# A change to a kernel

A Trainium2 kernel in raw Bass. Each change is traced through the code before it is run; then its result is given, and at the end why.

## The inputs

From the reference program:

~~~python
D_MODEL = 1024
BATCH = 1
SEQ = 1024
DEPTH = 2
GRID_W = 64
CTX_LEN = 256
HEAD_DIM = 64
ROPE_THETA = 10000.0
NORM_EPS = 1e-6
Q_BLOCK = 128
MIX_WIDTH = D_MODEL
A_HEADS = (MIX_WIDTH // 2) // (2 * HEAD_DIM)
A_QK = A_HEADS * 2 * HEAD_DIM
A_VDIM = 2 * HEAD_DIM
A_WIDTH = A_HEADS * A_VDIM
B_HEADS = (MIX_WIDTH // 2) // HEAD_DIM
B_WIDTH = B_HEADS * HEAD_DIM
NA_ROWS = 8
NA_COLS = 16
EVEN_IN = 2 * A_QK + A_WIDTH + 3 * B_WIDTH
C_HEADS = (MIX_WIDTH // 2) // HEAD_DIM
C_KV_HEADS = 2
C_REP = C_HEADS // C_KV_HEADS
C_Q = C_HEADS * HEAD_DIM
C_KV = C_KV_HEADS * HEAD_DIM
WINDOW = 128
D_HEADDIM = 64
D_INNER = MIX_WIDTH // 2
D_HEADS = D_INNER // D_HEADDIM
D_GROUPS = 2
D_HPG = D_HEADS // D_GROUPS
D_STATE = 128
D_CONV = 5
D_XBC = D_INNER + 2 * D_GROUPS * D_STATE
SSD_CHUNK = 128
ODD_IN = C_Q + 2 * C_KV + D_XBC + D_INNER + 2 * D_HEADS
N_EXPERTS = 16
EXPERT_FF = D_MODEL
CAPACITY_FACTOR = 2
~~~

The reference program's inputs, by name, type and shape:

~~~text
x: float32 [1, 1024, 1024]
c: float32 [1, 1024]
ctx: float32 [1, 256, 1024]
c_ctx: float32 [1024]
l0_w_mod: float32 [1024, 6144]
l0_b_mod: float32 [6144]
l0_g_pre_mix: float32 [1024]
l0_g_post_mix: float32 [1024]
l0_g_pre_ffn: float32 [1024]
l0_g_post_ffn: float32 [1024]
l0_w_in: float32 [1024, 3072]
l0_w_out: float32 [1024, 1024]
l0_lam_q1: float32 [64]
l0_lam_k1: float32 [64]
l0_lam_q2: float32 [64]
l0_lam_k2: float32 [64]
l0_subln_g: float32 [128]
l0_rpb: float32 [8, 15, 31]
l0_w_router: float32 [1024, 16]
l0_w_gate: float32 [16, 1024, 1024]
l0_w_up: float32 [16, 1024, 1024]
l0_w_down: float32 [16, 1024, 1024]
l1_w_mod: float32 [1024, 6144]
l1_b_mod: float32 [6144]
l1_g_pre_mix: float32 [1024]
l1_g_post_mix: float32 [1024]
l1_g_pre_ffn: float32 [1024]
l1_g_post_ffn: float32 [1024]
l1_w_in: float32 [1024, 2320]
l1_w_out: float32 [1024, 1024]
l1_sinks: float32 [8]
l1_conv_w: float32 [5, 1, 1024]
l1_conv_b: float32 [1024]
l1_a_log_f: float32 [8]
l1_a_log_b: float32 [8]
l1_dt_bias_f: float32 [8]
l1_dt_bias_b: float32 [8]
l1_d_skip: float32 [8]
l1_gnorm_g: float32 [512]
l1_w_router: float32 [1024, 16]
l1_w_gate: float32 [16, 1024, 1024]
l1_w_up: float32 [16, 1024, 1024]
l1_w_down: float32 [16, 1024, 1024]
~~~

## The kernel

This version passes the check below. Parts that the changes do not touch are left out, as marked.

~~~python
from contextlib import ExitStack
import math
import concourse.bass as bass
from concourse import mybir
F32 = mybir.dt.float32
I32 = mybir.dt.int32
U32 = mybir.dt.uint32
ALU = mybir.AluOpType
ACT = mybir.ActivationFunctionType
AX = mybir.AxisListType
P = 128
BANK = 512
D = 1024
KD = D // P
SEQ, CTX = 1024, 256
NTX, NTC = SEQ // P, CTX // P
# ... lines 17 to 22 left out
HD = 64
START = 1
SCALE = HD ** -0.5
class Signals:
# ... lines 27 to 29 left out
    def new(self):
        self.count += 1
        return self.stack.enter_context(self.nc.semaphore(f"signal{self.count}"))
# ... lines 33 to 47 left out
class Stage:
# ... lines 49 to 53 left out
    def sb(self, name, shape, dt=F32):
        return self.stack.enter_context(self.nc.sbuf_tensor(f"{self.name}_{name}", shape, dt))
    def ps(self, name, shape, dt=F32):
        return self.stack.enter_context(self.nc.psum_tensor(f"{self.name}_{name}_ps", shape, dt))
    def sem(self, name):
        s = Stage.signals.take()
        self.sems.append(s)
        return s
    def renew(self, sp):
        Stage.signals.renew(sp)
    def pool_sem(self, K, name):
        return K.stack.enter_context(self.nc.semaphore(f"{self.name}_{name}"))
# ... lines 66 to 69 left out
class Ahead:
    def __init__(self, nc, K, name, side=None):
        self.nc, self.K, self.name, self.side, self.stack = nc, K, name, side, ExitStack()
    def __enter__(self):
        return self
    def sb(self, name, shape, dt=F32):
        return self.stack.enter_context(self.nc.sbuf_tensor(f"{self.name}_{name}", shape, dt, side=self.side))
    def sem(self, name):
        return Stage.signals.take()
# ... lines 79 to 83 left out
        self.eng, self.sem, self.before, self.base, self.n = eng, sem, 0, 0, 0
# ... lines 85 to 89 left out
        self.before, self.n, self.per = self.before + self.n, 0, per
# ... lines 91 to 109 left out
class FirstLoads(Ahead):
    SLOTS = 4
# ... lines 112 to 139 left out
class RestOfModulation:
    SLOTS = 4
    def __init__(self, nc, st, K, rest, accs, name="mod", places=None, w_in=None):
# ... lines 143 to 148 left out
        self.bias = st.sb(name + "_bias", [P, len(rest), BANK])
# ... lines 150 to 158 left out
        for a, (_, b_mod, _) in enumerate(self.rest):
# ... lines 160 to 171 left out
    def add_bias(self, dve, a, j):
# ... lines 173 to 175 left out
        self.nc.vector.tensor_tensor(self.rows[strip(j), a, :], self.accs[a % len(self.accs)][strip(j), :], self.bias[strip(j), a, :], ALU.add).then_inc(self.added, 1)
# ... lines 177 to 197 left out
class AttentionAhead(Ahead):
    PREP = [(which, list(range(j, min(j + 4, NT)))) for which in range(2) for j in range(0, NT, 4)]
    def __init__(self, nc, K, proj, rope, subln_g, lam_vectors):
        super().__init__(nc, K, "attn_a_ahead", side="right")
        sb, sem = self.sb, self.sem
# ... lines 203 to 207 left out
        self.rope_in, self.const_in, self.rope_done, self.t_done, self.t_out, self.dve_step, self.pool_step = (sem(n) for n in (
# ... lines 209 to 211 left out
    def load_constants(self, eng):
# ... lines 213 to 215 left out
        for j, vec in enumerate(self.lam_vectors):
            eng.dma_start(self.lv[:, j, :], vec.rearrange("(a n) -> a n", a=1).broadcast_to([P, HD])).then_inc(self.const_in, 16)
# ... lines 218 to 230 left out
    def turn(self, pe, T, at):
        which, tiles = self.PREP[at]
        rotated, raw = ((self.qr, self.q), (self.kr, self.k))[which]
        pe.wait_ge(self.rope_done, START + 2)
        if at >= 2:
            pe.wait_ge(self.t_out, START + at - 1)
# ... lines 237 to 239 left out
    def turned(self, act, T, at):
        which, tiles = self.PREP[at]
        act.wait_ge(self.t_done, START + at + 1)
        to = (self.qT, self.kT)[which][0][:, tiles[0] * P:(tiles[-1] + 1) * P]
        self.nc.scalar.activation(to, T[at % 2][:, 0:len(tiles), :].rearrange("p a b -> p (a b)"), ACT.Copy,
                                  scale=SCALE if which == 0 else 1.0).then_inc(self.t_out, 1)
def project(nc, K, begun, following, res, mod, w_in, proj, window_bias):
    ROUNDS = w_in.shape[1] // BANK
    SLOTS, ORDER, PAIRS = FirstLoads.SLOTS, FirstLoads.ORDER, FirstLoads.HALF
# ... lines 249 to 253 left out
    with Stage(nc, "proj0") as st:
# ... lines 255 to 263 left out
        gate, bias, cond_rows = K.gate, ob[:, 1, 0], ob[:, 1, 1]
# ... lines 265 to 267 left out
        T = tp[0]
# ... lines 269 to 276 left out
        copied = st.pool_sem(K, "copied")
# ... lines 278 to 286 left out
        with nc.Block() as block:
# ... lines 288 to 307 left out
            def _(pool):
# ... lines 309 to 313 left out
                for first, source in ((0, begun.sources[0]), (SEQ, begun.sources[1])):
                    pool.dma_start(res[first:first + source.shape[0], :], source).then_inc(copied, 16)
# ... lines 316 to 318 left out
                pool.wait_ge(copied, 32)
            @block.scalar
            def _(act):
                def evacuate(i):
                    cond = ORDER[i] // NTX
                    act.wait_ge(tp_done, START + i + 1)
                    for k in range(HALF, KD):
                        a = nc.scalar.activation(hT[:, k, ORDER[i] * P:(ORDER[i] + 1) * P], tp[i % 2][1][:, k - HALF, :], ACT.Identity,
                                                 bias=shift[:, cond, k:k + 1], scale=gain[:, cond, k:k + 1])
                    a.then_inc(ha_done, 1)
                def normed(i):
                    s = i % SLOTS
                    act.wait_ge(xt_in[s], START + 16 * (i // SLOTS + 1))
                    nc.scalar.activation(sq[:], xt[:, s], ACT.Square, scale=D ** -0.5, accum_out=ms[:, i:i + 1]).then_inc(ms_done, 1)
# ... lines 333 to 338 left out
                    nc.scalar.activation(xn[:, i % 2], xt[:, s], ACT.Copy, scale=ms[:, i:i + 1]).then_inc(xn_done, 1)
                def keep(b):
                    act.wait_ge(mm_done, START + b * STEPS + 1)
                    after(act, dve_out, 3 * b)
                    nc.scalar.activation(kept[:, 0], X[b % 2][:, left], ACT.Copy).then_inc(act_out, 1)
                    act.wait_ge(mm_done, START + b * STEPS + 2)
                    nc.scalar.activation(kept[:, 1], Z[:, left], ACT.Copy).then_inc(act_out, 1)
                    act.wait_ge(mm_done, START + b * STEPS + 3)
                    nc.scalar.activation(kept[:, 2], X[b % 2][:, left], ACT.Copy).then_inc(act_out, 1)
                def last_quarter(b):
# ... lines 349 to 352 left out
                    nc.scalar.activation(ob[:, b % 2, 1, left], X[b % 2][:, left], ACT.Copy).then_inc(act_out, 1)
# ... lines 354 to 358 left out
                for j in range(GROUPS):
                    act.dma_start(bias[strip(j), :], begun.b_mod[j * BANK:(j + 1) * BANK].rearrange("(a n) -> a n", a=1).broadcast_to([2, BANK])).then_inc(bias_in, 16)
# ... lines 361 to 474 left out
            def _(dve):
# ... lines 476 to 519 left out
                nc.vector.memset(bias, 0.0).then_inc(cleared, 1)
# ... lines 521 to 528 left out
                nc.vector.tensor_tensor(cond_rows, acc[:], bias, ALU.add).then_inc(cond_rows_done, 1)
# ... lines 530 to 557 left out
class Constants:
    def __init__(self, nc, stack):
        self.stack = stack
        self.ident = stack.enter_context(nc.sbuf_tensor("ident", [P, P], F32))
        self.neg_half = stack.enter_context(nc.sbuf_tensor("neg_half", [P, 16], F32))
        self.gate = stack.enter_context(nc.sbuf_tensor("cond_gate", [P, 2, KD], F32))
        self.eps = stack.enter_context(nc.sbuf_tensor("eps", [P, 16], F32))
        with Stage(nc, "const") as st:
            filled = st.sem("filled")
            with nc.Block() as block:
                @block.gpsimd
                def _(pool):
                    nc.gpsimd.memset(self.neg_half[:], -0.5).then_inc(filled, 1)
                    nc.gpsimd.memset(self.eps[:], EPS).then_inc(filled, 1)
                    nc.gpsimd.memset(self.ident[:], 0.0).then_inc(filled, 1)
# ... lines 573 to 576 left out
def rotate_pairs(eng, link, src, dst, cos, sin, t1, t2):
    pair = src[:, 0:NTX, :].rearrange("p t (n two) -> p t n two", two=2)
# ... lines 579 to 585 left out
def differential_attention(nc, K, first, following, proj, layer_idx, out, rest):
    H = 4
    V0 = 2 * BANK
    LAM_INIT = 0.8 - 0.6 * math.exp(-0.3 * layer_idx)
    ITEMS = H * NT
    AHEAD = 3
    SLOTS = 3
# ... lines 593 to 597 left out
    def rounds(t):
        first, n = (0, NT) if t < NTX else (NTX, NTC)
        return [list(range(j, min(j + 4, first + n))) for j in range(first, first + n, 4)]
    PREP = first.PREP
# ... lines 602 to 604 left out
    chunk_at, turn_at = [0], [len(PREP)]
# ... lines 606 to 608 left out
    with Stage(nc, "attn_a") as st:
# ... lines 610 to 617 left out
        aT = st.sb("aT", [P, NT, P])
# ... lines 619 to 624 left out
        nmx = st.sb("nmx", [P, SLOTS, 2])
# ... lines 626 to 628 left out
        S = [[st.ps(f"s{s}{m}", [P, BANK]) for m in range(2)] for s in range(2)]
        T = [st.ps(f"t{s}", [P, 4, P]) for s in range(2)]
        O = st.ps("o", [P, BANK])
        const_in, rope_done, t_done, t_out, q_in, k_in = first.const_in, first.rope_done, first.t_done, first.t_out, first.q_in, first.k_in
        (s_done, r_done, c_done, a_done, o_done, o_out, lam_sum, lam_exp, dve_step, pool_step) = (st.sem(n) for n in (
            "s_done r_done c_done a_done o_done o_out lam_sum lam_exp dve_step pool_step").split())
        v_in = [st.sem(f"v_in{s}") for s in range(2)]
        copied = [st.sem(f"copied{m}") for m in range(2)]
# ... lines 637 to 641 left out
        with nc.Block() as block:
            @block.sync
            def _(sp):
                def load_qk(h):
                    if h >= 2:
                        sp.wait_ge(t_done, START + turn_at[(h - 2) * NT + len(PREP) + 1])
                    first.load_qk(sp, h)
                def load_v(h):
                    if h >= 2:
                        sp.wait_ge(o_done, START + (h - 1) * NT)
# ... lines 652 to 666 left out
            def _(pool):
                link = Link(pool, pool_step)
                def rotate(h, sources):
                    s = h % 2
                    for src, dst, loaded in sources:
                        pool.wait_ge(loaded[s], START + 16 * (h // 2 + 1))
                        pool.wait_ge(t_done, START + turn_at[(h - 1) * NT] if h >= 2 else START + len(PREP))
                        rotate_pairs(nc.gpsimd, link, src[s], dst, cos, sin, t1, t2)
                        pool.sem_inc(rope_done, 1)
                def normalise(h, first=0, end=NT):
                    s, n = h % 2, end - first
                    part = ob[:, s, first:end]
                    pool.wait_ge(o_out, START + h * NT + end)
# ... lines 680 to 697 left out
            def _(act):
                act.wait_ge(lam_sum, START + 1)
                nc.scalar.activation(ls[:], ls[:], ACT.Exp).then_inc(lam_exp, 1)
                def prep_out(h, which, tiles, at):
# ... lines 702 to 704 left out
                    nc.scalar.activation(to, T[at % 2][:, 0:len(tiles), :].rearrange("p a b -> p (a b)"), ACT.Copy,
                                         scale=SCALE if which == 0 else 1.0).then_inc(t_out, 1)
                def exp(n, m):
                    s, w = n % SLOTS, keys(n % NT)[1]
                    act.wait_ge(copied[m], START + chunk_at[n + 1])
                    if n >= SLOTS:
                        act.wait_ge(c_done, START + n - SLOTS + 1)
                    nc.scalar.activation(e[:, s, m, 0:w], e[:, s, m, 0:w], ACT.Exp, bias=nmx[:, s, m:m + 1], scale=-1.0,
                                         accum_out=sums[:, s, m:m + 1]).then_inc(exp_done[m], 1)
                def transposed(n, j):
                    tiles, at = rounds(n % NT)[j], turn_at[n] + j
                    act.wait_ge(t_done, START + at + 1)
                    nc.scalar.activation(aT[:, tiles[0]:tiles[-1] + 1, :], T[at % 2][:, 0:len(tiles), :], ACT.Copy).then_inc(t_out, 1)
                def output(n):
                    h, t = divmod(n, NT)
                    act.wait_ge(o_done, START + n + 1)
# ... lines 721 to 724 left out
                    nc.scalar.activation(sq[:, n % 2], O[:, 0:P], ACT.Square, scale=r[:, n % 4, 0:1],
                                         accum_out=ms[:, h % 2, t:t + 1]).then_inc(o_out, 1)
# ... lines 727 to 751 left out
            def _(dve):
# ... lines 753 to 759 left out
                def copy(n, j, m):
# ... lines 761 to 763 left out
                    if j >= 1:
                        dve.wait_ge(copied[m], START + i)
                    elif n >= SLOTS:
                        dve.wait_ge(a_done, START + n - SLOTS + 1)
                    nc.vector.tensor_scalar(e[:, s, m, c:c + w], S[i % 2][m][:, 0:w], -1.0, nmx[:, s, m:m + 1] if j else None,
                                            ALU.mult, ALU.min, accum_out=nmx[:, s, m:m + 1]).then_inc(copied[m], 1)
                def reciprocals(n):
                    for m in range(2):
                        dve.wait_ge(exp_done[m], START + n + 1)
                    if n >= 4:
                        dve.wait_ge(o_out, START + n - 3)
# ... lines 775 to 779 left out
                def combine(n):
# ... lines 781 to 783 left out
                    if n >= 2:
                        dve.wait_ge(t_done, START + turn_at[n - 2] + len(rounds((n - 2) % NT)))
# ... lines 786 to 814 left out
            def _(pe):
                def prepare(h, which, tiles, at):
# ... lines 817 to 823 left out
                    pe.wait_ge(t_out, START + at - 1)
# ... lines 825 to 827 left out
                def score(n, j):
                    h, t = divmod(n, NT)
                    i, first, (c, w) = chunk_at[n] + j, keys(t)[0], chunks(t)[j]
                    if j == 0:
                        pe.wait_ge(t_out, START + (turn_at[(h - 1) * NT + len(PREP) + 1] if h else len(PREP)))
                    if i >= 2:
                        for m in range(2):
                            pe.wait_ge(copied[m], START + i - 1)
# ... lines 836 to 839 left out
                def turn_round(n, j):
# ... lines 841 to 843 left out
                    pe.wait_ge(t_out, START + at - 1)
# ... lines 845 to 848 left out
                def weigh_values(n, j):
# ... lines 850 to 852 left out
                    pe.wait_ge(t_out, START + turn_at[n] + j + 1)
                    if j == 0 and n >= 1:
                        pe.wait_ge(o_out, START + n)
                    last = rounds(t)[-1][-1]
                    for kt in rounds(t)[j]:
                        mm = nc.tensor.matmul(O[:, 0:P], aT[:, kt, :], v[:, h % 2, kt, :], start=(kt * P == keys(t)[0]), stop=(kt == last))
                    if kt == last:
                        mm.then_inc(o_done, 1)
# ... lines 861 to 884 left out
class WindowBias:
# ... lines 886 to 894 left out
    def spread(self, sp):
# ... lines 896 to 898 left out
        for h in range(8):
            last = 1 if h == 7 else 0
            sp.dma_start(table[:, h * 15 * LINE:(h + 1) * 15 * LINE + last], zeros[:, 0:15 * LINE + last]).then_inc(self.cleared, 16)
# ... lines 902 to 941 left out
class BandAhead(Ahead):
# ... lines 943 to 947 left out
    def load_qk(self, sp):
        for h2 in range(2):
            sp.dma_start(self.q[:, 0:NTX, h2 * HD:(h2 + 1) * HD], self.rows[:, 0:NTX, h2 * 4 * HD:(h2 * 4 + 1) * HD]).then_inc(self.q_in, 16)
        sp.dma_start(self.k[:], self.rows[:, :, BANK:BANK + P]).then_inc(self.k_in, 16)
class MixAhead(Ahead):
# ... lines 953 to 961 left out
    def load_chunk(self, eng, k, to, done):
        if k in self.from_rows or self.from_turned[0]:
            eng.dma_start(to[:], self.w_out[k * P:(k + 1) * P, :]).then_inc(done, 16)
        else:
            for m in range(2):
                first = (m * 4 + k) * HD
                eng.dma_start(to[m * HD:(m + 1) * HD, :], self.w_out[first:first + HD, :]).then_inc(done, 16)
# ... lines 969 to 971 left out
def local_attention(nc, K, kind, proj, lines=None, sinks=None, first=None, following=None):
    near = kind == "near"
    PAIRS = 4
    NL = 5 if near else 3
    W = NL * P + CTX
    NQ = NT if near else NTX
    ITEMS = PAIRS * NQ
    AHEAD = 3
    SLOTS = 4
    CLASSES = 5 if near else 3
    HEADS = 2 if near else 1
# ... lines 983 to 988 stand in the diff
        if t >= NTX:
            return 0
        return {0: 0, 1: 1, 6: 3, 7: 4}.get(t, 2) if near else {0: 0, 7: 2}.get(t, 1)
    def span(t):
# ... lines 993 to 998 stand in the diff
        ctx = max(c, NL * P)
        return local + ([(ctx, SEQ + ctx - NL * P, c + w - ctx)] if c + w > ctx else [])
# ... lines 1001 to 1008 stand in the diff
    PREP = Q_PREP + K_PREP if near else Q_PREP
    FIRST = [] if near else Q_PREP + K_PREP
    def tile(n):
        return (n + NTX) % NQ if near else n % NQ
    def prep_of(n):
        i, t = divmod(n, NQ)
        return [PREP[t - 1]] if i + 1 < PAIRS and 1 <= t <= len(PREP) else []
    chunk_at, turn_at = [0], [len(FIRST)]
    for n in range(ITEMS):
        chunk_at.append(chunk_at[n] + len(chunks(tile(n))))
        turn_at.append(turn_at[n] + len(rounds(tile(n))) + len(prep_of(n)))
    def prepared(i):
        return turn_at[(i - 1) * NQ + len(PREP) + 1] if i else len(FIRST)
    def turned_by(engine, at):
        return (at + 1 - engine) // 2
    with Stage(nc, "attn_" + kind) as st:
        v = st.sb("v", [P, BUFS, NT, P])
        if near:
            q, k = [first.q, st.sb("q", [P, NT, P])], [first.k, st.sb("k", [P, NT, P])]
            qT, kT = [first.qT, st.sb("qT", [P, ROWS])], [first.kT, st.sb("kT", [P, ROWS])]
        else:
            q, k = [first.q, st.sb("q1", [P, NT, P])], [first.k]
# ... lines 1031 to 1052 stand in the diff
        rows = proj.rearrange("(t p) n -> p t n", p=P)
        if near:
            bias_in = [[st.sem(f"bias_in{s}{cls}") for cls in range(CLASSES)] for s in range(2)]
            PARTS = [(h2, cls, a) for h2 in range(2) for cls in range(CLASSES) for a in range(2)]
        else:
            sunk = st.sem("sunk")
            sink = st.sb("sink", [P, 2, PAIRS])
            nsink = st.sb("nsink", [P, 2, PAIRS])
# ... lines 1061 to 1065 left out
        def outside(eng, link, engine, s):
            for cls in range(CLASSES):
                for a in range(2):
                    at = bias_rows(cls, a)[0]
                    for x, y in ((0, at * GRID), ((at + 8) * GRID, NL * P)):
                        if y > x:
                            link(engine.memset(bias[a * GRID:(a + 1) * GRID, s, :, cls, x:y], NEG))
        def bias_parts(eng, i, parts):
            s = i % 2
            for h2, cls, a in parts:
                at, rel = bias_rows(cls, a)
                first = (i * 2 * 15 + h2 * 15 + rel) * GRID
                eng.dma_start(bias[a * GRID:(a + 1) * GRID, s, h2, cls, at * GRID:(at + 8) * GRID],
                              lines[:, first:first + 8 * GRID]).then_inc(bias_in[s][cls], 16)
        with nc.Block() as block:
            @block.sync
            def _(sp):
                def load_qk(i):
                    s = i % 2
                    if i >= (3 if near else 2):
                        sp.wait_ge(t_done, START + prepared(i - 2))
                    if near:
                        sp.dma_start(q[s][:], rows[:, :, Q0 + i * P:Q0 + (i + 1) * P]).then_inc(q_in[s], 16)
                        sp.dma_start(k[s][:], rows[:, :, K0 + i * P:K0 + (i + 1) * P]).then_inc(k_in[s], 16)
                    else:
                        for h2 in range(2):
                            at = Q0 + (h2 * PAIRS + i) * HD
                            sp.dma_start(q[s][:, 0:NQ, h2 * HD:(h2 + 1) * HD], rows[:, 0:NQ, at:at + HD]).then_inc(q_in[s], 16)
                def load_bias(i):
                    if i >= 2:
                        for m in range(2):
                            sp.wait_ge(copied[m], START + chunk_at[(i - 1) * NQ])
                    bias_parts(sp, i, PARTS if i else PARTS[:len(PARTS) // 2])
                def load_v(i):
                    if i >= 2:
                        sp.wait_ge(o_done, START + (i - 1) * NQ)
# ... lines 1102 to 1122 left out
            def _(pool):
                link = Link(pool, pool_step)
                if near:
                    for s in range(2):
                        link(nc.gpsimd.memset(bias[:, s, :, :, NL * P:W], 0.0))
# ... lines 1128 to 1130 left out
                else:
                    link(nc.gpsimd.memset(bias[:], 0.0))
                    def after_query(cls, c):
                        link(nc.gpsimd.affine_select(out=bias[:, 0, 0, cls, c * P:(c + 1) * P], in_=bias[:, 0, 0, cls, c * P:(c + 1) * P],
                                                     compare_op=ALU.is_ge, fill=NEG, base=0, pattern=[[-1, P]], channel_multiplier=1))
                    def before_query(cls, c):
                        link(nc.gpsimd.affine_select(out=bias[:, 0, 0, cls, c * P:(c + 1) * P], in_=bias[:, 0, 0, cls, c * P:(c + 1) * P],
                                                     compare_op=ALU.is_ge, fill=NEG, base=0, pattern=[[1, P]], channel_multiplier=-1))
                    after_query(0, 1)
                    link(nc.gpsimd.memset(bias[:, 0, 0, 0, 2 * P:3 * P], NEG))
                    before_query(1, 0)
                    after_query(1, 2)
                    link(nc.gpsimd.memset(bias[:, 0, 0, 2, 0:P], NEG))
# ... lines 1144 to 1152 left out
                    for n in range(ITEMS):
                        sink_column(n)
            def copy_turned(eng, at, to, tiles, scale):
                here = T[at % 3][:, 0:tiles, :].rearrange("p a b -> p (a b)")
                if at % 2 == 0:
                    eng.wait_ge(t_done, START + at + 1)
                    nc.scalar.activation(to, here, ACT.Copy, scale=scale).then_inc(t_out[0], 1)
                else:
                    eng.wait_ge(t_done, START + at + 1)
                    nc.vector.tensor_scalar(to, here, scale, None, ALU.mult).then_inc(t_out[1], 1)
            def prep_out(eng, i, which, tiles, at):
                to = (qT[i % 2], kT[i % BUFS])[which][:, tiles[0] * P:(tiles[-1] + 1) * P]
                copy_turned(eng, at, to, len(tiles), SCALE if which == 0 else 1.0)
# ... lines 1166 to 1171 stand in the diff
                def exp(n, m):
                    s, (first, end) = n % SLOTS, span(tile(n))
                    act.wait_ge(copied[m], START + chunk_at[n + 1])
                    if n >= SLOTS:
                        act.wait_ge(r_done, START + n - SLOTS + 1)
                    if not near:
                        act.wait_ge(sunk, START + n + 1)
# ... lines 1179 to 1189 stand in the diff
                    if at % 2 == 0:
                        prep_out(act, 0, which, tiles, at)
                for n in range(AHEAD - 1):
                    exp(n, 0)
                    exp(n, 1)
# ... lines 1195 to 1202 stand in the diff
                            turned(act, n, j)
                    if waiting:
                        exp(ahead, waiting.pop(0))
                    if 3 in mine:
                        turned(act, n, 3)
                    for m in waiting:
                        exp(ahead, m)
                    for which, tiles in prep_of(n):
# ... lines 1211 to 1217 stand in the diff
                def scores(n, j, m):
                    s, (c, w) = n % SLOTS, chunks(tile(n))[j]
                    i, pair = chunk_at[n] + j, n // NQ
                    dve.wait_ge(s_done, START + i + 1)
                    if n % NQ == 0 and j == 0 and m == 0 and pair < (2 if near else PAIRS):
                        dve.wait_ge(ready, START + (1, 3)[pair] if near else START + 1)
                    if near and tile(n) in (0, 1, 2, 6, 7) and j == 0 and m == 0:
                        dve.wait_ge(bias_in[pair % 2][bias_class(tile(n))], START + 16 * 4 * (pair // 2 + 1))
                    if j >= 1:
                        dve.wait_ge(copied[m], START + i)
                        first = nmx[:, s, m:m + 1]
                    else:
# ... lines 1230 to 1238 stand in the diff
                    if n >= 4:
                        dve.wait_ge(o_out, START + n - 3)
                    nc.vector.reciprocal(r[:, n % 4, :], sums[:, n % SLOTS, :]).then_inc(r_done, 1)
                    dve.wait_ge(r_done, START + n + 1)
# ... lines 1243 to 1250 stand in the diff
                for n in range(AHEAD):
                    if near and n == NTC:
                        outside(dve, link, nc.vector, 0)
                    for j in range(len(chunks(tile(n)))):
                        scores(n, j, 0)
                        scores(n, j, 1)
                reciprocals(0)
                for n in range(ITEMS):
                    ahead = n + AHEAD
                    todo = list(range(len(chunks(tile(ahead))))) if ahead < ITEMS else []
                    mine = [j for j in range(len(rounds(tile(n)))) if (turn_at[n] + j) % 2 == 1]
# ... lines 1262 to 1271 left out
                    if n + 1 < ITEMS:
# ... lines 1273 to 1276 left out
                    for which, tiles in prep_of(n):
                        at = turn_at[n + 1] - 1
                        if at % 2 == 1:
                            prep_out(dve, n // NQ + 1, which, tiles, at)
                output(ITEMS - 1)
            @block.tensor
            def _(pe):
                def slot_free(at):
                    if at >= 3:
                        pe.wait_ge(t_out[(at - 3) % 2], START + (at - 3) // 2 + 1)
                def prepare(i, which, tiles, at):
                    if which == 0:
                        pe.wait_ge(q_in[i % 2], START + (16 * ((i + 1) // 2) if near else 32 * (i // 2 + 1)))
                        src = q[i % 2]
                    else:
                        pe.wait_ge(k_in[i % BUFS], START + (16 * ((i + 1) // 2) if near else 16))
                        src = k[i % BUFS]
                    slot_free(at)
                    for j, t in enumerate(tiles):
                        mm = nc.tensor.transpose(T[at % 3][:, j, :], src[:, t, :], K.ident[:])
                    mm.then_inc(t_done, 1)
                def score(n, j):
                    i, t = n // NQ, tile(n)
                    at, (c, w) = chunk_at[n] + j, chunks(t)[j]
                    if n % NQ == 0 and j == 0:
                        for s in range(2):
                            after(pe, t_out[s], turned_by(s, prepared(i)))
                    if at >= 2:
                        for m in range(2):
                            pe.wait_ge(copied[m], START + at - 1)
                    for to, first, width in runs(t, c, w):
                        for m in range(2):
                            mm = nc.tensor.matmul(S[at % 2][m][:, to - c:to - c + width], qT[i % 2][m * HD:(m + 1) * HD, t * P:(t + 1) * P],
                                                  kT[i % BUFS][m * HD:(m + 1) * HD, first:first + width], start=True, stop=True)
                    mm.then_inc(s_done, 1)
                def turn_round(n, j):
                    at = turn_at[n] + j
                    if j == 0:
# ... lines 1315 to 1338 stand in the diff
                    for j in range(len(chunks(tile(n)))):
                        score(n, j)
                for n in range(ITEMS):
                    ahead = n + AHEAD
                    todo = list(range(len(chunks(tile(ahead))))) if ahead < ITEMS else []
                    turns = len(rounds(tile(n)))
                    for j in range(min(turns, 3)):
                        turn_round(n, j)
                    for j in todo:
# ... lines 1348 to 1354 stand in the diff
                        weigh_values(n, j)
def mix_out(nc, name, K, first, tiles, mixed, mod, g_post, g_pre, res, normed, moe, listed, down=None):
    HALF = KD // 2
    ROWS0 = first.from_rows[0] * P
    STEPS = 7
    PAIRS = tiles // 2
    SEQUENCE = [t for p in range(NTX // 2) for t in (p, p + NTX // 2)] + list(range(NTX, tiles))
    ORDER = list(first.from_turned) + list(first.from_rows)
    left, right = slice(0, BANK), slice(BANK, D)
    with Stage(nc, name) as st:
# ... lines 1365 to 1387 left out
        nmx = st.sb("nmx", [P, 1])
# ... lines 1389 to 1393 left out
        TO = st.ps("to", [P, HALF, P])
        TX = [st.ps(f"tx{h}", [P, 4, P]) for h in range(2)]
        X = [st.ps(f"x{s}", [P, BANK]) for s in range(2)]
        Z, W = st.ps("z", [P, BANK]), st.ps("w", [P, BANK])
        L = st.ps("l", [P, BANK])
        (wr_in, late_in, vec_in, vec_done, to_done, o_out, mm_done, act_out, dve_out, cols_done, sums_done, ms1, rs1, r_done, x_done, ms2, rs2, xn_done, tx_done, hv, ha,
         strips_done, strips_out, l_done, mx_done, ex_done, aff_done, at_done, af_done, filled, zeros_in, dve_step, pool_step) = (st.sem(n) for n in (
             "wr_in late_in vec_in vec_done to_done o_out mm_done act_out dve_out cols_done sums_done ms1 rs1 r_done x_done ms2 rs2 xn_done tx_done hv ha "
# ... lines 1402 to 1408 left out
        def listed_at(n):
            group, tile = divmod(SEQUENCE[n], NTX // 2)
# ... lines 1411 to 1415 left out
        with nc.Block() as block:
# ... lines 1417 to 1471 left out
            def _(act):
                def keep(p, i, bank, step):
                    act.wait_ge(mm_done, START + STEPS * p + step + 1)
                    after(act, dve_out, 3 * p)
                    nc.scalar.activation(part[:, i], bank[:], ACT.Copy).then_inc(act_out, 1)
                def last_quarter(p):
# ... lines 1478 to 1482 left out
                    nc.scalar.activation(y[:, n % 4, left], X[p % 2][:], ACT.Copy).then_inc(act_out, 1)
                def square_y(n):
# ... lines 1485 to 1488 left out
                    nc.scalar.activation(sq[:], y[:, n % 4], ACT.Square, scale=D ** -0.5, accum_out=ms[:, n % 2, 0:1]).then_inc(ms1, 1)
                def square_x(n):
                    act.wait_ge(x_done, START + n + 1)
                    nc.scalar.activation(sq[:], xr[:, n % 2, :], ACT.Square, scale=D ** -0.5, accum_out=ms[:, n % 2, 1:2]).then_inc(ms2, 1)
                def scaled(n):
# ... lines 1494 to 1497 left out
                    nc.scalar.activation(xn[:, slot, :], xr[:, slot, :], ACT.Copy, scale=rs[:, slot, 1:2]).then_inc(xn_done, 1)
# ... lines 1499 to 1510 left out
                def exp(n):
                    act.wait_ge(mx_done, START + n + 1)
                    nc.scalar.activation(ex[:], L[:, 0:E], ACT.Exp, bias=nmx[:], accum_out=es[:]).then_inc(ex_done, 1)
                def copy_strips(n):
                    act.wait_ge(strips_done, START + n + 1)
                    after(act, l_done, n)
                    nc.scalar.activation(strips[:], TX[1][:, 0, :], ACT.Copy).then_inc(strips_out, 1)
# ... lines 1518 to 1557 left out
            def _(dve):
                link = Link(dve, dve_step)
                top, low = [w[k] for k in ORDER[:HALF]], [w[k] for k in ORDER[HALF:]]
                def turned_rows(n):
# ... lines 1562 to 1565 left out
                    dve.sem_inc(o_out, 1)
# ... lines 1567 to 1616 left out
                def largest(n):
                    dve.wait_ge(l_done, START + n + 1)
                    nc.vector.tensor_reduce(nmx[:], L[:, 0:E], AX.X, ALU.max, negate=True).then_inc(mx_done, 1)
# ... lines 1620 to 1690 left out
            def _(pe):
                def turn_rows(n):
                    pe.wait_ge(o_in[n % 2], START + 16 * (n // 2 + 1))
                    if n >= 1:
                        pe.wait_ge(o_out, START + n)
# ... lines 1696 to 1698 left out
                def step(p, i):
# ... lines 1700 to 1708 left out
                    elif i == 1:
                        if p == 0 and w_late:
                            pe.wait_ge(late_in, START + 16)
                        pe.wait_ge(o_out, START + 2 * p + 1)
# ... lines 1713 to 1766 left out
                def turn_affinity(n):
                    pe.wait_ge(aff_done, START + n + 1)
                    nc.tensor.transpose(L[0:E, P:2 * P], ex[:], K.ident[:]).then_inc(at_done, 1)
# ... lines 1770 to 1822 left out
        self.nc, self.K, self.with_ctx = nc, K, with_ctx
# ... lines 1824 to 1830 left out
        self.first = st.sb("first", [P, E])
# ... lines 1832 to 1863 left out
        first, second = self.lane(0), self.lane(1)
# ... lines 1865 to 1887 left out
class FrontAhead(Ahead):
    SLOTS = 3
# ... lines 1890 to 1937 left out
def experts(nc, name, K, with_ctx, listed, normed, mod, g_pre, w_gate, w_up, w_down, moe, following, out=None, down=None, last_third=None):
# ... lines 1939 to 1943 left out
    with Stage(nc, name) as st:
# ... lines 1945 to 1997 left out
        with nc.Block() as block:
# ... lines 1999 to 2121 left out
            def _(act):
# ... lines 2123 to 2139 left out
                def square(t):
                    act.wait_ge(m_in[t % M_SLOTS], START + 16 * (t // M_SLOTS + 1))
                    after(act, ms_done, t)
                    nc.scalar.activation(sq[:], m[:, t % M_SLOTS, :], ACT.Square, scale=D ** -0.5, accum_out=ms[:, t:t + 1]).then_inc(ms_done, 1)
                with act.Fori(0, E - 1 if ends else E) as e:
# ... lines 2145 to 2149 left out
                    nc.scalar.activation(y[:, 0:BANK], Y[0][:], ACT.Copy, scale=wt[:]).then_inc(ya, 1)
                    if with_ctx:
                        act.wait_ge(yc_done, START + e + 2)
                        nc.scalar.activation(yc[:], YC[:, 0:D // 4], ACT.Copy, scale=wtc[:]).then_inc(yc_out, 1)
                if down:
                    closing.store(act)
                if ends:
# ... lines 2157 to 2163 left out
                    for h in range(2):
                        act.wait_ge(row_done, START + h + 1)
                        nc.scalar.activation(sq[:, h * BANK:(h + 1) * BANK], y[:, h * BANK:(h + 1) * BANK], ACT.Square, scale=D ** -0.5,
                                             accum_out=last_ms[:, h:h + 1]).then_inc(row_ms, 1)
# ... lines 2168 to 2319 left out
class Kept:
    def __init__(self, nc, stack):
        def sb(name, shape):
            return stack.enter_context(nc.sbuf_tensor(f"kept_{name}", shape, F32))
# ... lines 2324 to 2329 left out
def front(nc, K, kept, first, res, proj, moe):
    SLOTS = FrontAhead.SLOTS
# ... lines 2332 to 2337 left out
    with Stage(nc, "front") as st:
# ... lines 2339 to 2358 left out
        T = [tp[0][0], tp[0][1], tp[1][0]]
# ... lines 2360 to 2373 left out
        with nc.Block() as block:
# ... lines 2375 to 2420 left out
            def _(act):
# ... lines 2422 to 2430 left out
                def evacuate(t):
                    act.wait_ge(tp_done, START + t + 1)
                    for k in range(4, KD):
                        a = nc.scalar.activation(hT[:, k, t * P:(t + 1) * P], tp[t % 2][1][:, k - 4, :], ACT.Identity,
                                                 bias=shift[:, t // NTX, k:k + 1], scale=gain[:, t // NTX, k:k + 1])
# ... lines 2436 to 2617 left out
def scan(nc, K, kept, w_in, proj, d_skip, gnorm_g, rope, out, following):
# ... lines 2619 to 2631 left out
    seen, ends = {}, {}
# ... lines 2633 to 2639 left out
    with Stage(nc, "scan") as st:
# ... lines 2641 to 2646 left out
        last = st.sb("last", [P, 2, H8])
# ... lines 2648 to 2668 left out
        ST, OF, YD, F = (st.ps(n, [P, BANK]) for n in ("st", "of", "yd", "f"))
# ... lines 2670 to 2677 left out
        w_sem, k_in, q_out, o_out = ([st.sem(f"{n}{s}") for s in range(2)] for n in ("w_in", "k_in", "q_out", "o_out"))
# ... lines 2679 to 2685 left out
        def rotate(eng, link, t, done):
            s = t % 2
            pair = qk[:, s, :].rearrange("p (h n two) -> p h n two", two=2, n=HD)
# ... lines 2689 to 2954 left out
        K = Constants(nc, stack)
# ... lines 2956 to 3019 left out
~~~

## The check

Each version is built for the chip and then run in the instruction-level simulator with its race detector on. The run must end, and the outputs must be finite and agree with the reference within bounds. A version can fail by a data race, a semaphore race, a deadlock, NaN or inf, wrong values, a read of memory that it has not written, or a refusal by the build. The simulator fills memory that was never written with NaN and refuses most reads of bytes that still belong to an earlier tile.

## Change 1, to the kernel above

~~~diff
--- before.py
+++ after.py
@@ -983,6 +983,7 @@
     BUFS = 2 if near else 1
     Q0, K0, V0 = (NEAR_Q, NEAR_Q + BANK, NEAR_Q + 2 * BANK) if near else (0, 512, 640)
     BIG = 3.0e38
+    FACTOR = None
     def start(t):
         return min(max(t - NL // 2, 0), NTX - NL)
     def bias_class(t):
@@ -993,6 +994,8 @@
         return (0, W) if t < NTX else (NL * P, W)
     def chunks(t):
         first, end = span(t)
+        if not near:
+            return [(0, NL * P), (NL * P, CTX)]
         return [(c, min(BANK, end - c)) for c in range(first, end, BANK)]
     def runs(t, c, w):
         local = [(c, start(t) * P + c, min(c + w, NL * P) - c)] if c < NL * P else []
@@ -1001,8 +1004,10 @@
     def rounds(t):
         seen = [(c * P, start(t) + c) for c in range(NL)] if t < NTX else []
         seen += [(NL * P + c * P, NTX + c) for c in range(NTC)]
-        every = [(m, c, vt, n == 0, n == len(seen) - 1) for n, (c, vt) in enumerate(seen) for m in range(2)]
+        every = [(m, c, vt, n == 0, n == len(seen) - 1) for n, (c, vt) in enumerate(seen) for m in range(2)] + [FACTOR]
         return [every[j:j + 4] for j in range(0, len(every), 4)]
+    def factor_of(n):
+        return len([entry for group in rounds(tile(n)) for entry in group]) - 1
     MOST = 2 * (NL + NTC)
     Q_PREP = [(0, list(range(j, min(j + 4, NQ)))) for j in range(0, NQ, 4)]
     K_PREP = [(1, list(range(j, min(j + 4, NT)))) for j in range(0, NT, 4)]
@@ -1031,22 +1036,20 @@
             qT, kT = [st.sb(f"qT{s}", [P, NQ * P]) for s in range(2)], [st.sb("kT", [P, ROWS])]
         bias = st.sb("bias", [P, BUFS, HEADS, CLASSES, W])
         e = st.sb("e", [P, SLOTS, 2, W + 1])
-        aT = st.sb("aT", [P, MOST, P])
+        aT = st.sb("aT", [P, MOST + 1, P])
         turned_out = following.turned
-        rT = st.sb("rT", [P, 2, P])
         nmx = st.sb("nmx", [P, SLOTS, 2])
         sums = st.sb("sums", [P, SLOTS, 2])
         r = st.sb("r", [P, 4, 2])
         rw = st.sb("rw", [P, 4, 2, HD])
         S = [[st.ps(f"s{s}{m}", [P, BANK]) for m in range(2)] for s in range(2)]
         T = [st.ps(f"tr{s}", [P, 4, P]) for s in range(3)]
-        O = st.ps("o", [P, 2, 2, P])
+        O = st.ps("o", [P, 2, P])
         (ready, s_done, r_done, rw_done, t_done, o_done, o_out, pool_step, dve_step, const_in) = (st.sem(n) for n in (
             "ready s_done r_done rw_done t_done o_done o_out pool_step dve_step const_in").split())
         q_in, k_in, v_in = ([st.sem(f"{n}{s}") for s in range(2)] for n in ("q_in", "k_in", "v_in"))
         if not near:
             q_in[0], k_in[0] = first.q_in, first.k_in
-        rT_done = st.sem("rT_done")
         copied = [st.sem(f"copied{m}") for m in range(2)]
         exp_done = [st.sem(f"exp_done{m}") for m in range(2)]
         t_out = [st.sem(f"t_out{s}") for s in range(2)]
@@ -1166,6 +1169,8 @@
             def turned(eng, n, j):
                 seen = rounds(tile(n))[j]
                 to = aT[:, 4 * j:4 * j + len(seen), :].rearrange("p a b -> p (a b)")
+                if n >= 1 and j == factor_of(n - 1) // 4:
+                    eng.wait_ge(o_out, START + n)
                 copy_turned(eng, turn_at[n] + j, to, len(seen), 1.0)
             @block.scalar
             def _(act):
@@ -1179,11 +1184,6 @@
                         end = W + 1
                     nc.scalar.activation(e[:, s, m, first:end], e[:, s, m, first:end], ACT.Exp, bias=nmx[:, s, m:m + 1], scale=-1.0,
                                          accum_out=sums[:, s, m:m + 1]).then_inc(exp_done[m], 1)
-                def turned_factor(n):
-                    act.wait_ge(o_done, START + n + 1)
-                    if n >= 2:
-                        act.wait_ge(o_out, START + n - 1)
-                    nc.scalar.activation(rT[:, n % 2, :], O[:, n % 2, 1, :], ACT.Copy).then_inc(rT_done, 1)
                 if near:
                     bias_parts(act, 0, PARTS[len(PARTS) // 2:])
                 for at, (which, tiles) in enumerate(FIRST):
@@ -1195,8 +1195,6 @@
                 for n in range(ITEMS):
                     ahead = n + AHEAD - 1
                     waiting = [m for m in range(2) if ahead < ITEMS]
-                    if n >= 1:
-                        turned_factor(n - 1)
                     mine = [j for j in range(len(rounds(tile(n)))) if (turn_at[n] + j) % 2 == 0]
                     for j in mine:
                         if j < 3:
@@ -1211,7 +1209,6 @@
                         at = turn_at[n + 1] - 1
                         if at % 2 == 0:
                             prep_out(act, n // NQ + 1, which, tiles, at)
-                turned_factor(ITEMS - 1)
             @block.vector
             def _(dve):
                 link = Link(dve, dve_step)
@@ -1230,9 +1227,13 @@
                         first = BIG if near else nsink[:, m, pair:pair + 1]
                         if n >= SLOTS:
                             dve.wait_ge(t_done, START + turn_at[n - SLOTS] + len(rounds(tile(n - SLOTS))))
-                    nc.vector.tensor_tensor_reduce(e[:, s, m, c:c + w], S[i % 2][m][:, 0:w],
-                                                   bias[:, pair % BUFS, m % HEADS, bias_class(tile(n)), c:c + w], -1.0, first,
-                                                   ALU.add, ALU.min, nmx[:, s, m:m + 1]).then_inc(copied[m], 1)
+                    if c and not near:
+                        nc.vector.tensor_scalar(e[:, s, m, c:c + w], S[i % 2][m][:, 0:w], -1.0, first, ALU.mult, ALU.min,
+                                                accum_out=nmx[:, s, m:m + 1]).then_inc(copied[m], 1)
+                    else:
+                        nc.vector.tensor_tensor_reduce(e[:, s, m, c:c + w], S[i % 2][m][:, 0:w],
+                                                       bias[:, pair % BUFS, m % HEADS, bias_class(tile(n)), c:c + w], -1.0, first,
+                                                       ALU.add, ALU.min, nmx[:, s, m:m + 1]).then_inc(copied[m], 1)
                 def reciprocals(n):
                     for m in range(2):
                         dve.wait_ge(exp_done[m], START + n + 1)
@@ -1243,8 +1244,10 @@
                     nc.vector.tensor_copy(rw[:, n % 4], r[:, n % 4, :].unsqueeze(2).to_broadcast([P, 2, HD])).then_inc(rw_done, 1)
                 def output(n):
                     i, t = n // NQ, tile(n)
-                    dve.wait_ge(rT_done, START + n + 1)
-                    nc.vector.tensor_tensor(turned_out[:, i, t * P:(t + 1) * P], O[:, n % 2, 0, :], rT[:, n % 2, :], ALU.mult).then_inc(o_out, 1)
+                    at = turn_at[n] + len(rounds(t)) - 1
+                    dve.wait_ge(o_done, START + n + 1)
+                    dve.wait_ge(t_out[at % 2], START + at // 2 + 1)
+                    nc.vector.tensor_tensor(turned_out[:, i, t * P:(t + 1) * P], O[:, n % 2, :], aT[:, factor_of(n), :], ALU.mult).then_inc(o_out, 1)
                 for at, (which, tiles) in enumerate(FIRST):
                     if at % 2 == 1:
                         prep_out(dve, 0, which, tiles, at)
@@ -1315,24 +1318,28 @@
                         for m in range(2):
                             pe.wait_ge(exp_done[m], START + n + 1)
                     slot_free(at)
-                    for b, (m, c, _, _, _) in enumerate(rounds(tile(n))[j]):
-                        mm = nc.tensor.transpose(T[at % 3][:, b, :], e[:, n % SLOTS, m, c:c + P], K.ident[:])
+                    for b, entry in enumerate(rounds(tile(n))[j]):
+                        if entry is FACTOR:
+                            pe.wait_ge(rw_done, START + n + 1)
+                            mm = nc.tensor.transpose(T[at % 3][:, b, :], rw[:, n % 4].rearrange("p m c -> p (m c)"), K.ident[:])
+                        else:
+                            m, c = entry[:2]
+                            mm = nc.tensor.transpose(T[at % 3][:, b, :], e[:, n % SLOTS, m, c:c + P], K.ident[:])
                     mm.then_inc(t_done, 1)
                 def weigh_values(n, j):
                     i, at = n // NQ, turn_at[n] + j
                     if n % NQ == 0 and j == 0:
                         pe.wait_ge(v_in[i % BUFS], START + 16 * (i // 2 + 1 if near else 1))
+                    if n >= 1 and j == 0:
+                        pe.wait_ge(o_out, START + n)
                     pe.wait_ge(t_out[at % 2], START + at // 2 + 1)
-                    for b, (m, _, vt, first, last) in enumerate(rounds(tile(n))[j]):
-                        mm = nc.tensor.matmul(O[m * HD:(m + 1) * HD, n % 2, 0, :], v[:, i % BUFS, vt, m * HD:(m + 1) * HD], aT[:, 4 * j + b, :],
-                                         start=first, stop=last)
-                    if j == len(rounds(tile(n))) - 1:
-                        mm.then_inc(o_done, 1)
-                def turn_factor(n):
-                    pe.wait_ge(rw_done, START + n + 1)
-                    if n >= 1:
-                        pe.wait_ge(o_out, START + n)
-                    nc.tensor.transpose(O[:, n % 2, 1, :], rw[:, n % 4].rearrange("p m c -> p (m c)"), K.ident[:])
+                    for b, entry in enumerate(rounds(tile(n))[j]):
+                        if entry is not FACTOR:
+                            m, _, vt, first, last = entry
+                            mm = nc.tensor.matmul(O[m * HD:(m + 1) * HD, n % 2, :], v[:, i % BUFS, vt, m * HD:(m + 1) * HD], aT[:, 4 * j + b, :],
+                                                  start=first, stop=last)
+                            if last and m:
+                                mm.then_inc(o_done, 1)
                 for at, (which, tiles) in enumerate(FIRST):
                     prepare(0, which, tiles, at)
                 for n in range(AHEAD):
@@ -1348,7 +1355,6 @@
                         score(ahead, j)
                     for j in range(3, turns):
                         turn_round(n, j)
-                    turn_factor(n)
                     for which, tiles in prep_of(n):
                         prepare(n // NQ + 1, which, tiles, turn_at[n + 1] - 1)
                     for j in range(turns):
~~~

### Trace

1. Hunks in order.
 - `FACTOR = None` is a new constant.
 - `chunks` for the far kind becomes (0,384),(384,256).
 - `rounds` appends a FACTOR entry, and `factor_of(n)` is its index.
 - `aT` grows to MOST+1, `rT` and `rT_done` go, and PSUM `O` becomes [P,2,P].
 - `turned` gains an `o_out` wait.
 - `turned_factor` and its two calls leave ACT.
 - `scores` uses `tensor_scalar` for the far second chunk.
 - `output` waits on `o_done` and `t_out` and reads `aT`.
 - `turn_round` transposes `rw` into T, `weigh_values` gains an `o_out` wait and skips FACTOR, and `turn_factor` and its call go.

2. Far chunks. NL=3, W=640, and all eight far tiles are below NTX, so span is (0,640). The old split was (0,512),(512,128), so the count stays 2 and `chunk_at` is unchanged. `runs(t,0,384)` gives a local run of 384; ctx = max(0,384) = 384 and 384 > 384 is false, so there is no context run. `runs(t,384,256)` skips the local part and gives (384, SEQ, 256). Columns to-c run 0..255 of a 512-column bank. Every e column 0..639 is written.

3. Does dropping the bias for the second chunk alter values? Pool writes `memset(bias[:], 0.0)`. The printed masks touch 2P:3P at most, and `after_query(1, 2)` ends at column 384. Context columns 384..639 carry zero in the printed lines, so adding them changed nothing.

4. The new operands are `-1.0, first, ALU.mult, ALU.min, accum_out=nmx`. At c=384, j is 1, so `first = nmx[:, s, m:m + 1]` after `dve.wait_ge(copied[m], START + i)`. That wait orders the scalar read after its write, which matters because the Trainium skill says DVE's drain does not make a same-engine read safe. The attention function for differential heads has the identical form with `nmx[:, s, m:m + 1] if j else None`, so min folds a running value and the stored element is -S. The `tensor_tensor_reduce` stores -(S+bias), the same sign. There is one PSUM tensor input and fp32 throughout.

5. Round counts. A near full tile has 14+1 entries: groups 4,4,4,3, with FACTOR at index 14 in group 3. Near context has 4+1: groups 4 and [FACTOR], with FACTOR at 4 in group 1. Far has 10+1: groups 4,4,3, FACTOR at 10 in group 2. Largest `aT` slices are 12:15 of 15 (near) and 8:11 of 11 (far). For `aT` plus `rT`, near goes from 14+2 blocks to 15, so space falls. T has 4 places per bank, and no group exceeds 4. Near context now takes 2 turns; `turn_at` uses `len(rounds(...))`, so `prepared`, `turned_by` and parities follow.

6. Is the factor right? `rw[:, n % 4]` as (m c) is 128 columns, so its transpose has row m*64+c holding r[query,m]. `O[m * HD:(m + 1) * HD, n % 2, :]` has the same row layout. `copy_turned(..., 1.0)` copies it. Output multiplies a PSUM input by an SBUF input, which is within the limit of one PSUM tensor.

7. Who orders `rw`? PE waits `rw_done >= START + n + 1` before the transpose. Reuse at n+4: `reciprocals` waits `o_out >= START + n + 1`, hence output(n), which itself waited for the factor's copy and so for its transpose. The slot is safe.

8. `output` waits. For n=0 far, FIRST has 2+3=5 entries, so turn_at[0]=5, at=7, parity 1, and `t_out[1] >= START+4`: indices 1,3,5,7, exactly four increments by DVE. For even at, ACT's count is likewise at//2+1. `o_done` fires on `if last and m`, once per item, on the final m=1 matmul; the Trainium skill says matmuls complete in program order, so the m=0 half is done as well. In the [FACTOR] group no matmul issues and `mm` is never used.

9. Can a later `turned` overwrite the factor before output reads it? `if n >= 1 and j == factor_of(n - 1) // 4` waits `o_out >= START + n`, meaning output(n-1). Far always meets this at j=2. The irregular case is near n=9 (tile 7, index 14) to n=10 (tile 8), which has groups 0 and 1 only and never reaches j=3. Index 14 is next written at n=12 (tile 0), where the guard tests j=1. Is that unguarded? PE passed `weigh_values(10, 0)`, which waits o_out >= START+10, before turning item 12, and the copy waits on `t_done` of that turn. Output(9) is therefore finished.

10. O is one bank. PE writes O[:, n%2] while DVE could read the other half; the Trainium skill says such a pair collides even at different columns. `weigh_values` at j==0 waits `o_out >= START + n`, so output(n-1) is finished before any matmul of item n. The m halves sit at partitions 0-63 and 64-127, separate quadrants, so the two start flags do not clear each other's bits.

11. Removed waits. ACT lost its `o_done` waits along with `rT`. Its remaining exp has `copied`, `r_done` and `sunk`; its copies have `t_done`, and the aT reads by item n-1's matmuls precede the turn on PE. Nothing printed relies on `rT_done` any more: `output` now waits on `o_done` and `t_out`.

12. Cycles? `turn_round(n,2)` far waits rw of n, made by `reciprocals(n)`: before the loop for n=0, else apparently in DVE trip n-1. That trip needs scores n+2, which PE issues in its own trip n-1. For ACT, `turned(n,2)` needs output(n-1), which needs `o_done` from PE's trip n-1 and the factor copy from trip n-1. Neither needs ACT's later work, so no cycle shows.

13. For DVE, `turned(dve, n, j)` needs its own earlier output(n-1). The trip's ten lines after `mine` are left out, so that position is not visible. `output(ITEMS - 1)` after the loop suggests output(n-1) is in trip n, and only an output placed after the factor's group would block. No printed line shows this.

14. Forecast: values, counts, buffers and bank use close. The riskiest access is output's read of `aT[:, factor_of(n), :]` against the next item's copy, closed by `eng.wait_ge(o_out, START + n)` and, across context tiles, by the wait in `weigh_values`. The residual risk is a hang from the unseen DVE order. A pass is expected.

Verdict before the run: it passes the check (chance of passing: 82 in 100).

### Result

The version passed the check. It also gave the right result on a Trainium2 chip.

## Why change 1 passed

A near version failed with a data race:

~~~text
RaceCondition: Single-core race (core 0)
WRITE(attn_near_aT) without proper synchronization with prior op READ(attn_near_aT) which is DVE instruction #583, but this WRITE is only synchronized with DVE instructions through #572.
Prior Instruction I-6929 : DVE TensorTensor wait:S[signal108]>=3 out=[dt.float32@mix0_ahead_turned_set+1152:[[5120, 128], [1, 128]]] in=[dt.float32@attn_near_o_ps_set+128:[[256, 128], [1, 128]], dt.float32@attn_near_aT_set+512:[[1920, 128], [1, 128]]] op=AluOpType.mult  update:S[signal93]++1
[cut]
~~~

From that version to this one:

~~~diff
--- before.py
+++ after.py
@@ -1170,5 +1170,5 @@
                 seen = rounds(tile(n))[j]
                 to = aT[:, 4 * j:4 * j + len(seen), :].rearrange("p a b -> p (a b)")
-                if FACTOR in seen and n >= 1:
+                if n >= 1 and j == factor_of(n - 1) // 4:
                     eng.wait_ge(o_out, START + n)
                 copy_turned(eng, turn_at[n] + j, to, len(seen), 1.0)
~~~

The riskiest access is DVE's `output(n-1)` reading `aT[:, factor_of(n - 1), :]` while the next item's turned blocks are copied into the same `aT`. The factor index depends on the tile: 4 for a near context tile, 14 for a full one.

The message shows the break. The reader has `attn_near_aT_set+512`, which is block 4, output offset 1152 = 9 × 128 and O offset 128, so it is n=1, tile 9. Item 2 is tile 0, whose four groups carry FACTOR only in group 3, while block 4 lies in group 1. The near version's `FACTOR in seen` therefore let group 1 be copied with no `o_out` wait. The writer is likely ACT, since `turn_at[2] + 1` is 6, an even turn; the message names only the DVE reader. `weigh_values(1, 0)` waits only for output(0), and `weigh_values(2, 0)` comes after the turn.

This version tests `j == factor_of(n - 1) // 4`, which is 1 here, and waits `o_out >= START + 2`.

After tile 7 the next item has no group 3, but `weigh_values(10, 0)` waits for output(9) before item 12 is turned. The deciding rule comes from code and message: the copy of the group that overwrites the old factor must be ordered after the output that reads it, here by the guard on that group or, after tile 7, by the wait in `weigh_values`. The version also gave the right result on a chip.

The trace in hindsight. The forecast was right. Step 9 decided it: it tied the guard to the previous item's factor index and closed the passage from tile 7 to tile 8. It did not run the passage from tile 9 to tile 0, the one the message shows.

Step 14's "across context tiles, by the wait in `weigh_values`" holds for the case of step 9, from item 9 across items 10 and 11 to item 12. It does not reach from n=1 to n=2: there that wait covers only output(0) before the turn, and the guard at j=1 protects block 4. The recounted numbers hold.

Steps 12 and 13 rested on left-out DVE lines; the passing run settles the hang they left open for this version.

To carry over. When a value is kept at a tile-dependent index of a buffer that the next item refills, place the wait on the group that overwrites the previous item's index, and try each passage between tiles of different length.
